# A change to a kernel

A Trainium2 kernel in raw Bass. Each change is traced through the code before it is run; then its result is given, and at the end why.

## The inputs

From the reference program:

~~~python
D_MODEL = 1024
BATCH = 1
SEQ = 256
DEPTH = 2
CHUNK = 64
N_MIXERS = 2
POOL_WINDOWS = (2, 4, 8, 16)
POOL_GROUPS = len(POOL_WINDOWS)
POOL_GW = D_MODEL // POOL_GROUPS
N_HEADS = 16
HEAD_DIM = D_MODEL // N_HEADS
LEFT_CHUNKS = 8
BAND_CHUNKS = LEFT_CHUNKS + 1
BAND = BAND_CHUNKS * CHUNK
REL_CLIP = 256
D_FF = 2816
CONV_W = 3
N_A = (DEPTH + 1) // 2
N_B = DEPTH // 2
EPS = 1e-6
DEPTH_2 = 1
RET_HEADS = 8
RET_DK = 64
RET_DV = 128
RET_CHUNK = 128
ROPE_BASE = 10000.0
SB_HEADS = 8
SB_DH = 64
SB_BLOCK = 128
PEER_HEADS = 8
N_KEYS = 128
N_EXPERTS = N_KEYS * N_KEYS
PEER_TOPK = 16
PEER_DKEY = 256
PEER_CHUNK = 128
RET_QK = RET_HEADS * RET_DK
RET_V = RET_HEADS * RET_DV
SB_W = SB_HEADS * SB_DH
IN_SIZES = (RET_QK, RET_QK, RET_V, RET_V, SB_W, SB_W, SB_W, D_MODEL, D_MODEL)
IN_WIDTH = sum(IN_SIZES)
_drawn_inputs = setup_inputs
def setup_inputs(seed=0):
    out = dict(first_inputs(seed))
    for name, value in second_inputs(seed + 1).items():
        if name != "x":
            out[name + "_2"] = value
    return out
def setup_inputs(seed=0):
    import zlib
    import numpy as np
    out = dict(_drawn_inputs(seed))
    spreads = {}
    factors = {'attn_q_norm': 8.0,
     'attn_k_norm': 8.0,
     'attn_rel_bias': 3.495,
     'ffn_conv_b': 3.16,
     'norm_attn_2': 3.824,
     'ret_q_norm_2': 7.126,
     'ret_k_norm_2': 7.228,
     'ret_group_norm_2': 20.917,
     'sb_q_norm_2': 32.76,
     'sb_k_norm_2': 30.467,
     'norm_ffn_2': 28.128}
    for name, (base, spread) in spreads.items():
        noise = np.random.default_rng([zlib.crc32(name.encode()), seed]).standard_normal(out[name].shape)
        drawn = base * np.exp(spread * noise) if base else spread * noise
        out[name] = __import__('jax').numpy.asarray(drawn.astype(out[name].dtype))
    for name, factor in factors.items():
        out[name] = (out[name] * factor).astype(out[name].dtype)
    return out
~~~

## The kernel

This version passes the check below. Parts that the changes do not touch are left out, as marked.

~~~python
import math
from contextlib import ExitStack
import numpy as np
import concourse.bass as bass
from concourse import mybir
F = mybir.dt.float32
R = mybir.dt.float32r
U32 = mybir.dt.uint32
B16 = mybir.dt.bfloat16
ALU = mybir.AluOpType
ACT = mybir.ActivationFunctionType
AX = mybir.AxisListType.X
T = 256
D = 1024
KD = D // 128
# ... lines 16 to 29 left out
    PCOL[_n] = NPAR
    NPAR += _w
# ... lines 32 to 38 stand in the diff
NCOMMON = 129
def _order():
# ... lines 41 to 51 left out
    for g in (0, 2, 1, 3):
        names.extend(("qk", 4 * g + k) for k in range(4))
    names.extend([("v", k) for k in range(8)] + [("wo", k) for k in range(8)])
# ... lines 55 to 62 stand in the diff
    for m in range(1, 7):
        names.append(("rbr", m))
# ... lines 65 to 73 left out
AT = {name: b for b, name in enumerate(ORDER)}
ENTRY = [0, AT["gate0", 0], AT["qk", 0], AT["gate1", 0], AT["sqk", 0], AT["pq", 0]]
GAIN = ["mix_norm0", "ffn_norm0", "mix_norm1", "ffn_norm1", "norm_attn_2", "norm_ffn_2"]
SECOND = [b + 1 for b in ENTRY[1:]]
ATT, MIX, PQ, UP, WP = AT["qk", 0], AT["sqk", 0], AT["pq", 0], AT["u", 0], AT["w", 0]
NQUAD = T // 4
ROUTED = 42
QUAD = [ROUTED + 13 * i // 10 for i in range(NQUAD)]
QUAD_AT = {c: i for i, c in enumerate(QUAD)}
def low_on_pool(b):
    return PQ + 5 <= b < UP + ROUTED + 2
LOW = []
_made = [0, 0]
# ... lines 87 to 102 stand in the diff
PTR_BANK = (0, 1)
PV_BANK = [4, 5, 2, 3]
# ... lines 105 to 113 stand in the diff
    return 4 * meets_before(c)
def tmg_of(c):
# ... lines 116 to 121 stand in the diff
    return slice(64 * a, 64 * a + 64)
SPANS = ((0, 128), (128, 384))
TURN_SLOT = {27: 0, 42: 1}
def build(nc, wall, par, con, xt, rel, keys, out):
    ctx = ExitStack()
    with ctx:
        def sb(name, shape, dt=F, where=None):
            return (where or ctx).enter_context(nc.sbuf_tensor(name, shape, dt))
        def sem(name):
            return ctx.enter_context(nc.semaphore(name))
        XT = sb("XT", [128, KD, T])
        HH, HL = sb("HH", [128, KD, T], R), sb("HL", [128, KD, T], R)
        RAW = sb("RAW", [128, NRAW, BLK])
        WH, WL = sb("WH", [128, NSPLIT, BLK], R), sb("WL", [128, NSPLIT, BLK], R)
        PAR, COM = sb("PAR", [128, NPAR]), sb("COM", [128, NCOMMON])
        NHALF, ONEC = sb("NHALF", [128, 2, 8]), sb("ONEC", [128, 1])
        RN = sb("RN", [128, T])
        SM = [sb(f"SM{i}", [128, 2]) for i in range(3)]
        bank = [ctx.enter_context(nc.psum_tensor(f"ps{i}", [128, 512], F)) for i in range(8)]
        IDENT, ONE = COM[:, 0:128], COM[:, 128:129]
        def par_col(name, j=0):
            c = PCOL[name] + j
            return PAR[:, c:c + 1]
# ... lines 145 to 160 left out
        with ExitStack() as ph:
# ... lines 162 to 165 left out
            MX, NM, SE, RC = (sb(n, [128, 32], F, ph) for n in ("MX", "NM", "SE", "RC"))
            with ExitStack() as sub:
# ... lines 168 to 175 stand in the diff
            DEC = sb("DEC", [128, 8, 384], F, ph)
            RQ, RK, SQ, SK = (sb(n, [128, 4, T], F, ph) for n in ("RQ", "RK", "SQ", "SK"))
            RV, SV = sb("RV", [128, 2, D], F, ph), sb("SV", [128, 2, 512], F, ph)
            RG, GA, GB = (sb(n, [128, KD, T], F, ph) for n in ("RG", "GA", "GB"))
            SBH, SBL = sb("SBH", [128, 4, T], R, ph), sb("SBL", [128, 4, T], R, ph)
            ZS, LS, NS = (sb(n, [128, 2, 768], F, ph) for n in ("ZS", "LS", "NS"))
            RP = sb("RP", [128, 2, T], F, ph)
            MH, ML = sb("MH", [128, 3, T], R, ph), sb("ML", [128, 3, T], R, ph)
            MS = [[sb(f"MS{k}{i}", [128, 2, 2], F, ph) for i in range(3)] for k in range(2)]
            MT = [sb(f"MT{k}", [2, T], F, ph) for k in range(2)]
            EQ = sb("EQ", [128, 2, 8], F, ph)
            with ExitStack() as sub:
                MNAT, MSQ = (sb(n, [128, 2, 2, 512], F, sub) for n in ("MNAT", "MSQ"))
            RTH, RTL = sb("RTH", [128, KD, T], R, ph), sb("RTL", [128, KD, T], R, ph)
# ... lines 190 to 226 left out
        d_rel = [sem(f"d_rel{i}") for i in range(4)]
        d_dec = [sem(f"d_dec{i}") for i in range(4)]
        d_par, d_con, d_win, d_mid, d_iota, d_key, d_out = (sem(n) for n in (
            "d_par", "d_con", "d_win", "d_mid", "d_iota", "d_key", "d_out"))
        s_blk, s_hi, s_hip, s_lo, s_lop = (sem(n) for n in ("s_blk", "s_hi", "s_hip", "s_lo", "s_lop"))
        s_x, s_hh, s_hl, s_sq, s_sum, s_n1, s_ms, s_pw, s_iv, s_bc, s_rn, s_acc = (sem(n) for n in (
            "s_x", "s_hh", "s_hl", "s_sq", "s_sum", "s_n1", "s_ms", "s_pw", "s_iv", "s_bc", "s_rn", "s_acc"))
        s_const, s_bs, s_xb, s_pn, s_pm = (sem(n) for n in ("s_const", "s_bs", "s_xb", "s_pn", "s_pm"))
        s_v0, s_a1, s_v1, s_cv, s_silu, s_srn, s_v3, s_gh, s_gl = (sem(n) for n in (
            "s_v0", "s_a1", "s_v1", "s_cv", "s_silu", "s_srn", "s_v3", "s_gh", "s_gl"))
        s_ev, s_evn, s_hsum, s_hms, s_hpow, s_hinv, s_htr, s_hrt, s_hsel, s_hfin = (sem(n) for n in (
            "s_ev", "s_evn", "s_hsum", "s_hms", "s_hpow", "s_hinv", "s_htr", "s_hrt", "s_hsel", "s_hfin"))
        s_em, s_nsq, s_nq, s_nred, s_nms, s_npw, s_niv, s_nsc, s_nt, s_nev = (sem(n) for n in (
# ... lines 240 to 247 stand in the diff
        s_xin, s_xn, s_qt, s_pqk, s_scm, s_sc, s_route, s_gt, s_rtr = (sem(n) for n in (
            "s_xin", "s_xn", "s_qt", "s_pqk", "s_scm", "s_sc", "s_route", "s_gt", "s_rtr"))
        s_oh, s_pd, s_pp, s_bt, s_mm, s_mc, s_gel, s_tmg, s_xo = (sem(n) for n in (
# ... lines 251 to 260 left out
        def sync_program(sp):
# ... lines 262 to 266 left out
            for b in range(N_BLOCKS):
# ... lines 268 to 274 left out
                if ATT + 7 <= b < ATT + 23 and (b - ATT - 7) % 4 == 0:
                    g = (b - ATT - 7) // 4
# ... lines 277 to 283 stand in the diff
                    sp.dma_start(SEL1[:, :], con_at("sel1", 8)).then_inc(d_mid, 16)
                if MIX + 14 <= b < MIX + 22 and (b - MIX) % 2 == 0:
                    m = (b - MIX - 14) // 2
# ... lines 287 to 298 left out
        def pool_program(pool):
# ... lines 300 to 302 left out
            def group_power(g):
                pool.wait_ge(s_nms, g + 1)
                pool.tensor_tensor(NR[0][:, g], NR[1][:, g], NHALF[:, :, :], ALU.pow).then_inc(s_npw, 1)
# ... lines 306 to 308 left out
            def high(b):
                pool.wait_ge(d_raw[b % NRAW], 16 * (b // NRAW + 1))
                pool.wait_ge(s_blk, b - NSPLIT + 1)
                pool.tensor_copy(WH[:, b % NSPLIT, :], RAW[:, b % NRAW, :]).then_inc(s_hip, 1)
# ... lines 313 to 330 left out
            for n in range(3, 30):
# ... lines 332 to 334 left out
                if n in (5, 8, 13, 16):
                    group_power({5: 0, 8: 1, 13: 2, 16: 3}[n])
            second(3)
            power(3)
# ... lines 339 to 357 stand in the diff
                low_if_mine(b + 2)
                if high_on_pool(b + 2):
                    high(b + 2)
        def scalar_program(act):
            def high(b):
                act.wait_ge(d_raw[b % NRAW], 16 * (b // NRAW + 1))
                if b >= NSPLIT:
                    act.wait_ge(s_blk, b - NSPLIT + 1)
                act.activation(WH[:, b % NSPLIT, :], RAW[:, b % NRAW, :], ACT.Copy).then_inc(s_hi, 1)
            def enter(r):
                b0 = ENTRY[r]
                def square(m):
                    act.activation(SQN[:, m, :], XT[:, m, :], ACT.Square).then_inc(s_sq, 1)
# ... lines 371 to 442 left out
            def natural(dst, c, two, b):
                act.wait_ge(s_blk, b + 1)
                for t_ in range(2):
                    act.activation(dst[:, t_, 512 * c:512 * c + 512], bank[two[t_]][:, :], ACT.Identity,
                                   scale=SM[0][:, t_:t_ + 1]).then_inc(s_evn, 1)
            ffn(0)
            enter(2)
            def group_squares(g, squares):
                act.wait_ge(s_blk, (ATT if g < 4 else MIX) + NAT_LAST[g] + 1)
                if g >= 2:
                    act.wait_ge(s_nred, g - 1)
                for t_ in range(2):
                    act.activation(squares[:, g % 2, t_, :], bank[NAT_BANK[g][t_]][:, :], ACT.Square).then_inc(s_nsq, 1)
# ... lines 456 to 513 left out
            def stick_copied(m):
                if m >= 2:
                    act.wait_ge(s_zv, m - 1)
                for a in range(2):
                    act.wait_ge(s_z, 2 * m + a + 1)
                    act.activation(ZS[:, m % 2, 384 * a:384 * a + 384], bank[Z_BANK[m][a]][:, 0:384], ACT.Copy,
                                   scale=0.125).then_inc(s_zc, 1)
            def stick_abs(m):
                act.wait_ge(s_zc, 2 * m + 2)
                act.activation(LS[:, m % 2, :], ZS[:, m % 2, :], ACT.Abs).then_inc(s_zb, 1)
            def stick_softplus(two):
# ... lines 525 to 527 left out
                for m in two:
                    act.wait_ge(s_zx, m + 1)
                    act.activation(LS[:, m % 2, :], LS[:, m % 2, :], ACT.Ln, bias=ONEC[:, :]).then_inc(s_zl, 1)
            def stick_exp(m):
                act.wait_ge(s_za, 2 * m + 2)
                act.activation(LS[:, m % 2, :], ZS[:, m % 2, :], ACT.Exp).then_inc(s_ze, 1)
            def stick_high(m):
                act.wait_ge(s_zv, m + 1)
                act.activation(SBH[:, m, :], bank[Z_BANK[m][0]][:, 0:T], ACT.Copy).then_inc(s_sbh, 1)
            def retention_copied(m):
                act.wait_ge(s_u2, m + 1)
                if m >= 2:
                    act.wait_ge(s_rtl, 2 * m - 2)
# ... lines 541 to 546 stand in the diff
                    h = 2 * m + a
# ... lines 548 to 579 stand in the diff
                        retention_copied(m)
                    elif u == 3:
                        retention_centred(m)
                if n == 36:
                    act.wait_ge(s_ev, 8)
                    for k in range(2):
                        act.activation(RG[:, 4 * k:4 * k + 4, :], RG[:, 4 * k:4 * k + 4, :], ACT.Silu).then_inc(s_rgs, 1)
                if n in GATED_SLOT:
                    retention_high(GATED_SLOT[n])
                if n == 44:
# ... lines 590 to 599 stand in the diff
                        act.wait_ge(s_blk, AT["wout", m - 3] + 1)
# ... lines 601 to 671 left out
        def tensor_program(pe):
            def mm(o, l, r, start, stop):
                return pe.matmul(o, l, r, start=start, stop=stop, skip_group_check=True)
# ... lines 675 to 678 left out
            def project(b, o, hi, lo, nk=KD, base=0, per_k=None, half=None, done_k=None):
                wh, wl = WH[:, b % NSPLIT, :], WL[:, b % NSPLIT, :]
                for k in range(nk):
                    if per_k is not None:
                        pe.wait_ge(s_hl, per_k + k + 1)
                    c = slice(base + 128 * k, base + 128 * k + 128)
                    ins = mm3(o, wh[:, c], wl[:, c], hi[:, k, :], lo[:, k, :], k == 0, k == nk - 1)
                    if k == 3 and half is not None:
                        half()
                    if done_k is not None and k < nk - 1:
                        ins.then_inc(done_k, 1)
                return ins
            def block(b, o, hi=HH, lo=HL, per_k=None, half=None, done_k=None):
                wait_low(pe, b)
                project(b, o, hi, lo, KD, 0, per_k, half, done_k).then_inc(s_blk, 1)
# ... lines 694 to 715 left out
            def natural(b, kb, two, per_k=None):
                wait_low(pe, b)
                wh, wl = WH[:, b % NSPLIT, :], WL[:, b % NSPLIT, :]
                for k2 in range(2):
                    if per_k is not None:
                        pe.wait_ge(s_hl, per_k + 2 * kb + k2 + 1)
                    for t_ in range(2):
                        k, c = 2 * kb + k2, slice(512 * k2, 512 * k2 + 512)
                        ins = mm3(bank[two[t_]][:, :], HH[:, k, c128(t_)], HL[:, k, c128(t_)], wh[:, c], wl[:, c],
                                  k == 0, k == KD - 1)
                ins.then_inc(s_blk, 1)
# ... lines 727 to 730 left out
            def norm_spread(r, o):
                pe.wait_ge(s_iv, 4 * r + 4)
                mm(o[:, c128(0)], SM[0][:, 0:1].to_broadcast([128, 128]), IDENT, True, True)
                mm(o[:, c128(1)], SM[0][:, 1:2].to_broadcast([128, 128]), IDENT, True, True).then_inc(s_bc, 1)
# ... lines 735 to 782 left out
            def group_turned(g, nat):
                if g >= 6:
                    pe.wait_ge(s_rr, 4 * (g - 6) + 4)
                    pe.wait_ge(s_nsq, 2 * g + 2)
                elif g in SCALED:
                    pe.wait_ge(s_nsc, 2 * SCALED[g] + 2)
                else:
                    pe.wait_ge(s_nq, g + 2)
                    pe.wait_ge(s_nsq, 2 * g + 2)
# ... lines 792 to 798 stand in the diff
                    ins.then_inc(s_nt, 1)
            def scores(m):
                pe.wait_ge(s_nev, 4 if m < 4 else 8)
                if m:
                    pe.wait_ge(s_bia, 4 * m)
                for a in range(2):
                    o, r = bank[SCO_BANK[a]], head_rows(a)
                    mm(o[:, 0:128], Q[r, m, 0:128], K[r, m, 0:128], True, True)
                    mm(o[:, 128:384], Q[r, m, 128:256], K[r, m, :], True, True).then_inc(s_sco, 1)
# ... lines 808 to 831 left out
            for n in range(31):
# ... lines 833 to 858 left out
                for m in PV_SLOT.get(n, ()):
                    values(m)
            enter(3)
# ... lines 862 to 883 stand in the diff
                    h, r, l2 = 2 * m + a, head_rows(a), LS[:, m % 2, 384 * a:384 * a + 384]
                    mm(o[r, 0:T], SV[:, 0, 64 * h:64 * h + 64], l2[:, 0:T], True, False)
                    ins = mm(o[r, 128:T], SV[:, 1, 64 * h:64 * h + 64], l2[:, T:384], False, True)
                ins.then_inc(s_zv, 1)
            def retention_scores(m):
                pe.wait_ge(s_nev, 16)
                if m == 0:
                    pe.wait_ge(s_sbl, 4)
                else:
                    pe.wait_ge(s_ud, 4 * m)
                for a in range(2):
                    o, r = bank[a], head_rows(a)
                    mm(o[:, 0:T], RK[r, m, 0:128], RQ[r, m, :], True, True)
                    mm(o[:, T:384], RK[r, m, 128:T], RQ[r, m, 128:T], True, True).then_inc(s_u1, 1)
            def retention_values(m):
                pe.wait_ge(s_ud, 4 * m + 4)
# ... lines 900 to 905 stand in the diff
                    ins = mm(bank[2][:, o + 128:o + T], RV[:, 1, c128(h)], st[:, T:384], False, True)
                ins.then_inc(s_u2, 1)
# ... lines 908 to 914 stand in the diff
                pe.wait_ge(s_uq, m + 1)
# ... lines 916 to 921 left out
                ins.then_inc(s_hsum, 1)
            def retention_turn(m):
                pe.wait_ge(s_hinv, 4 * m + 4)
                for k in range(2):
                    ins = pe.transpose(bank[7][0:2, T + 128 * k:T + 128 * k + 128], MS[m % 2][0][:, k, :], IDENT)
# ... lines 927 to 961 stand in the diff
                        pe.wait_ge(s_sbl, 4)
# ... lines 963 to 976 stand in the diff
                    accumulate(b, MH[:, m % 3, :], ML[:, m % 3, :], m == 0)
                else:
                    accumulate_last(b, [(MH[:, m % 3, :], ML[:, m % 3, :]) for m in (6, 7)],
# ... lines 980 to 995 stand in the diff
                    if u == 0:
                        retention_scores(m)
                    elif u == 1:
                        retention_values(m)
                    elif u == 2:
# ... lines 1001 to 1009 stand in the diff
                for m in range(4):
                    ins = mm(bank[k][:, c128(m)], XT[:, 4 * (k % 2) + m, c128(k // 2)], IDENT, m == 0, False)
            ins.then_inc(s_xin, 1)
            def key_scores(q4):
                pe.wait_ge(d_key, 16)
                pe.wait_ge(s_qt, 4 * q4 + 4)
                for t_ in range(2):
                    if q4:
                        pe.wait_ge(s_sc, 2 * q4 - 1 + t_)
                    elif t_ == 0:
                        pe.wait_ge(s_rn, 4)
# ... lines 1021 to 1040 left out
            for l in range(3, 16):
                def half():
# ... lines 1043 to 1046 left out
            for c in range(128):
                def half():
# ... lines 1049 to 1070 left out
        def vector_program(dve):
            def tt(o, a, b, op):
                return dve.tensor_tensor(o, a, b, op)
            def stt(o, a, s, b, op0, op1):
                return dve.scalar_tensor_tensor(out=o, in0=a, scalar=s, in1=b, op0=op0, op1=op1)
# ... lines 1076 to 1091 left out
            def norm_root(r):
                y, ms, rt = SM[2][:, :], SM[1][:, :], SM[0][:, :]
                dve.wait_ge(s_pw, r + 1)
                tt(y, rt, rt, ALU.mult).then_inc(s_iv, 1)
                dve.wait_ge(s_iv, 4 * r + 1)
                tt(y, y, ms, ALU.mult).then_inc(s_iv, 1)
                dve.wait_ge(s_iv, 4 * r + 2)
                dve.tensor_scalar(y, y, -0.5, 1.5, ALU.mult, ALU.add).then_inc(s_iv, 1)
                dve.wait_ge(s_iv, 4 * r + 3)
                tt(rt, rt, y, ALU.mult).then_inc(s_iv, 1)
# ... lines 1102 to 1144 left out
            def norm_taken(r, o):
                dve.wait_ge(s_bc, SPREAD[r] + 1)
                dve.tensor_copy(RN[:, :], o[:, 0:T]).then_inc(s_rn, 1)
                dve.wait_ge(s_rn, SPREAD[r] + 1)
# ... lines 1149 to 1195 left out
            def take(n, o, src):
                dve.wait_ge(s_blk, n + 1)
                tt(o, src[:, 0:T], RN[:, :], ALU.mult).then_inc(s_ev, 1)
            def group_mean(g, squares):
                dve.wait_ge(s_nsq, 2 * g + 2)
                rt, ms, y = (x[:, g] for x in NR)
                dve.tensor_reduce(y, squares[:, g % 2].rearrange("p t (h d) -> p t h d", d=64), AX, ALU.add).then_inc(s_nred, 1)
                dve.wait_ge(s_nred, g + 1)
                dve.wait_ge(s_em, 1 + g // 4)
                stt(ms, y, 1.0 / 64, EM[:, :].unsqueeze(2).to_broadcast([128, 2, 8]), ALU.mult, ALU.add).then_inc(s_nms, 1)
# ... lines 1206 to 1208 left out
            def group_root(g, factor=1.0):
                rt, ms, y = (x[:, g] for x in NR)
                k = g - (g > 6)
                dve.wait_ge(s_npw, k + 1)
                tt(y, rt, rt, ALU.mult).then_inc(s_niv, 1)
                dve.wait_ge(s_niv, 4 * k + 1)
                tt(y, y, ms, ALU.mult).then_inc(s_niv, 1)
                dve.wait_ge(s_niv, 4 * k + 2)
                dve.tensor_scalar(y, y, -0.5 * factor, 1.5 * factor, ALU.mult, ALU.add).then_inc(s_niv, 1)
                dve.wait_ge(s_niv, 4 * k + 3)
                tt(rt, rt, y, ALU.mult).then_inc(s_niv, 1)
                dve.wait_ge(s_niv, 4 * k + 4)
            def heads(ap):
                return ap.rearrange("p (h d) -> p h d", d=64)
            def group_scaled(g, nat, src):
                for t_ in range(2):
                    tt(heads(nat[:, g % 2, t_, :]), heads(src[t_]), NR[0][:, g, t_, :].unsqueeze(2).to_broadcast([128, 8, 64]),
                       ALU.mult).then_inc(s_nsc, 1)
# ... lines 1227 to 1247 left out
            def natural_banks(g):
                return [bank[i][:, :] for i in NAT_BANK[g]]
# ... lines 1250 to 1281 left out
            def stick_terms(m):
                Z, L, N = ZS[:, m % 2, :], LS[:, m % 2, :], NS[:, m % 2, :]
                dve.wait_ge(s_zl, m + 1)
# ... lines 1285 to 1293 stand in the diff
                for a in range(2):
# ... lines 1295 to 1305 stand in the diff
            def tables():
                dve.wait_ge(d_mid, 112)
# ... lines 1308 to 1312 left out
            def rotated(g, t_):
# ... lines 1314 to 1327 left out
            def value_mean(m):
                dve.wait_ge(s_hsum, m + 1)
                sums = bank[7][:, 0:4].rearrange("p (k c) -> p k c", k=2)
                stt(MS[m % 2][1][:, :, :], sums, 1.0 / 128, EQ[:, :, 2 * m:2 * m + 2], ALU.mult, ALU.add).then_inc(s_hms, 1)
            def value_root(m):
                rt, ms, y = (x[:, :, :] for x in MS[m % 2])
                dve.wait_ge(s_hpow, m + 1)
# ... lines 1335 to 1340 left out
                tt(rt, rt, y, ALU.mult).then_inc(s_hinv, 1)
            def value_normed(m):
# ... lines 1343 to 1349 stand in the diff
                    h = 2 * m + a
                    dve.wait_ge(s_u1, h + 1)
# ... lines 1352 to 1354 left out
            def retention_gated(m):
                dve.wait_ge(s_rgs, 2)
                dve.wait_ge(s_hfin, 2 * m + 2)
                for a in range(2):
                    y = LS[:, m % 2, T * a:T * a + T]
                    tt(y, y, RG[:, 2 * m + a, :], ALU.mult).then_inc(s_ug, 1)
                for a in range(2):
                    h, y = 2 * m + a, LS[:, m % 2, T * a:T * a + T]
                    dve.wait_ge(s_rth, h + 1)
                    tt(RTL[:, h, :], y, RTH[:, h, :].bitcast(F), ALU.subtract).then_inc(s_rtl, 1)
            for n in range(3, 71):
                if n == 4:
                    tables()
# ... lines 1368 to 1399 stand in the diff
                if n in RBR_SLOT:
# ... lines 1401 to 1426 stand in the diff
                for m in range(4):
                    u = n - RETENTION - 5 * m
                    if u == 1:
# ... lines 1430 to 1440 stand in the diff
            enter(5)
# ... lines 1442 to 1591 left out
        block = ctx.enter_context(nc.Block())
# ... lines 1593 to 1646 left out
    return np.ascontiguousarray(np.concatenate(cols, axis=1))
# ... lines 1648 to 1651 left out
def _constants():
    c = np.zeros((128, NCON), np.float32)
    def put(name, v):
        o, n = CCOL[name]
        c[:, o:o + n] = v
    p = np.arange(128)
# ... lines 1658 to 1667 stand in the diff
    win = np.zeros((128, 4, 384))
# ... lines 1669 to 1676 left out
    diff = qpos - kpos
    put("decay", np.concatenate([np.where(diff >= 0, np.exp(np.log1p(-np.exp2(-5.0 - h)) * np.maximum(diff, 0)), 0.0)
                                 * 0.125 for h in range(8)], axis=1))
    freqs = (10000.0 ** (-np.arange(32, dtype=np.float32) / 32)).astype(np.float32)
    d = np.arange(128) % 64
    pos = (p[:, None] + 128 * (np.arange(128) // 64)[None, :]).astype(np.float32)
# ... lines 1683 to 1689 stand in the diff
    from concourse.bass_utils import run_bass_kernel_spmd
    i = {n: np.asarray(a) for n, a in inputs.items()}
# ... lines 1692 to 1707 left out
~~~

## The check

Each version is built for the chip and then run in the instruction-level simulator with its race detector on. The run must end, and the outputs must be finite and agree with the reference within bounds. A version can fail by a data race, a semaphore race, a deadlock, NaN or inf, wrong values, a read of memory that it has not written, or a refusal by the build. The simulator fills memory that was never written with NaN and refuses most reads of bytes that still belong to an earlier tile. The race detector takes semaphore waits and drains, with what follows from them, as order. Queue order serves between TensorE's matmuls and transposes, except in the row-tile case below; on another engine it does not order a compute instruction's write after an earlier compute instruction's read, whatever the distance. It also counts as data races, when nothing orders them, two engines on one PSUM bank and 32-partition quadrant, reads included; two matmuls from different row tiles of one tiling mode into one bank and quadrant; and two Pool instructions in which different Q7 cores both read or both write the same 16 partitions, the cores being counted from each operand's start partition. A wait on an engine's compute instruction covers its earlier compute instructions. Most reads of SBUF or PSUM bytes last written under another tensor's name are refused, padding included.

## Change 1, to the kernel above

~~~diff
--- before.py
+++ after.py
@@ -32,7 +32,7 @@
 CCOL = {}
 NCON = 0
 for _n, _w in [("ident", 128), ("one", 1), ("tri", 128), ("ones", 128),
-               ("cen", 128), ("sel1", 512), ("decay", 3072), ("nmask", 384), ("cos", 128), ("sin", 128),
+               ("cen", 128), ("sel1", 512), ("decay", 3072), ("mask", 128), ("cos", 128), ("sin", 128),
                ("win", 1536), ("iota", 128)]:
     CCOL[_n] = (NCON, _w)
     NCON += _w
@@ -55,8 +55,10 @@
     ffn(1)
     names.extend(("sqk", k) for k in range(8))
     names.extend(("sv", k) for k in range(4))
-    names.extend(("rqk", k) for k in range(8))
-    for name in ("rv", "rg", "ga", "gb"):
+    for half in range(2):
+        for name in ("rv", "rqk"):
+            names.extend((name, 4 * half + k) for k in range(4))
+    for name in ("rg", "ga", "gb"):
         names.extend((name, k) for k in range(8))
     names.extend(("sbbr", k) for k in range(4))
     names.append(("rbr", 0))
@@ -87,16 +89,17 @@
 for _b in range(N_BLOCKS):
     _made[low_on_pool(_b)] += 1
     LOW.append((low_on_pool(_b), _made[low_on_pool(_b)]))
+HIGH_MIX = (15, 16, 17, 23, 24, 25, 38, 46, 51, 55)
 def high_on_pool(b):
-    return b in SECOND or ATT + 5 <= b < ENTRY[3] or MIX + 5 <= b < ENTRY[5] or UP + ROUTED + 4 <= b < WP
+    return b in SECOND or ATT + 5 <= b < ENTRY[3] or b - MIX in HIGH_MIX or UP + ROUTED + 4 <= b < WP
 HIGH = []
 _made = [0, 0]
 for _b in range(N_BLOCKS):
     _made[high_on_pool(_b)] += 1
     HIGH.append((high_on_pool(_b), _made[high_on_pool(_b)]))
-NAT_BANK = [(4, 5), (6, 7), (4, 5), (6, 7), (4, 5), (6, 7), (6, 7), (4, 5)]
-NAT_LAST = [3, 7, 11, 15, 3, 7, 15, 19]
-NTR_BANK = [(0, 1), (2, 3), (4, 5), (6, 7), (0, 1), (2, 3), (6, 7), (4, 5)]
+NAT_BANK = [(4, 5), (6, 7), (4, 5), (6, 7), (4, 5), (6, 7), (4, 5), (4, 5)]
+NAT_LAST = [3, 7, 11, 15, 3, 7, 19, 27]
+NTR_BANK = [(0, 1), (2, 3), (4, 5), (6, 7), (0, 1), (2, 3), (4, 5), (2, 3)]
 SCALED = {1: 0, 3: 1, 4: 2, 5: 3}
 SPREAD = {1: 0, 3: 1, 4: 2, 5: 3}
 SCO_BANK = (2, 3)
@@ -105,9 +108,9 @@
 Z_BANK = [(0, 1), (2, 3)] * 2
 SCO_SLOT = {12: 0, 13: 1, 15: 2, 16: 3, 19: 4, 20: 5, 22: 6, 23: 7}
 PV_SLOT = {20: (0, 1), 21: (2, 3), 24: (4, 5), 26: (6,), 27: (7,)}
-STICK_SLOT = {12: (0, 1), 21: (2, 3)}
+STICK_SLOT = {12: (0, 1), 20: (2, 3)}
 RETENTION = 31
-GATED_SLOT = {42: 0, 43: 1, 48: 2, 53: 3}
+GATED_SLOT = {42: 0, 44: 1, 49: 2, 54: 3}
 RBR_SLOT = {57: 0, 58: 1, 60: 2, 62: 3, 64: 4, 66: 5, 68: 6, 69: 7}
 EXP_SLOT = {21: 0, 38: 1}
 def tokens_before(c):
@@ -116,6 +119,8 @@
     return sum(tokens_before(k) > 0 for k in range(c))
 def meets_before(c):
     return sum(at + 2 <= c for at in QUAD)
+def mixer_bank(i):
+    return (6, 4, 5)[i % 3]
 def c128(i):
     return slice(128 * i, 128 * i + 128)
 def head_rows(a):
@@ -168,8 +173,7 @@
                 ANAT, ASQ = (sb(n, [128, 2, 2, 512], F, sub) for n in ("ANAT", "ASQ"))
             AH, AL = sb("AH", [128, KD, T], R, ph), sb("AL", [128, KD, T], R, ph)
         with ExitStack() as ph:
-            NMASK = sb("NMASK", [128, 384], F, ph)
-            TRI, ONES, CEN = (sb(n, [128, 128], F, ph) for n in ("TRI", "ONES", "CEN"))
+            MASK, TRI, ONES, CEN = (sb(n, [128, 128], F, ph) for n in ("MASK", "TRI", "ONES", "CEN"))
             CS, SN = sb("CS", [128, 2, 64], F, ph), sb("SN", [128, 2, 64], F, ph)
             CG, SG = (sb(n, [128, 2, 2, 64], F, ph) for n in ("CG", "SG"))
             SEL1 = sb("SEL1", [8, 512], F, ph)
@@ -240,8 +244,8 @@
             "s_em", "s_nsq", "s_nq", "s_nred", "s_nms", "s_npw", "s_niv", "s_nsc", "s_nt", "s_nev"))
         s_mb, s_sco, s_bia, s_max, s_neg, s_exp, s_rec, s_prob, s_ptr, s_pt, s_pv, s_ah, s_al = (sem(n) for n in (
             "s_mb", "s_sco", "s_bia", "s_max", "s_neg", "s_exp", "s_rec", "s_prob", "s_ptr", "s_pt", "s_pv", "s_ah", "s_al"))
-        s_z, s_zc, s_zb, s_zx, s_zl, s_zn, s_zm, s_zs, s_zt, s_za, s_ze, s_zw, s_zv, s_sbh, s_sbl = (sem(n) for n in (
-            "s_z", "s_zc", "s_zb", "s_zx", "s_zl", "s_zn", "s_zm", "s_zs", "s_zt", "s_za", "s_ze", "s_zw", "s_zv", "s_sbh", "s_sbl"))
+        s_z, s_zc, s_zb, s_zx, s_zl, s_zn, s_zs, s_zt, s_za, s_ze, s_zv, s_sbh, s_sbl = (sem(n) for n in (
+            "s_z", "s_zc", "s_zb", "s_zx", "s_zl", "s_zn", "s_zs", "s_zt", "s_za", "s_ze", "s_zv", "s_sbh", "s_sbl"))
         s_tab, s_rc, s_rs, s_rr, s_u1, s_ud, s_u2, s_uy, s_u3, s_uc, s_uq, s_ug, s_rth, s_rtl = (sem(n) for n in (
             "s_tab", "s_rc", "s_rs", "s_rr", "s_u1", "s_ud", "s_u2", "s_uy", "s_u3", "s_uc", "s_uq", "s_ug", "s_rth", "s_rtl"))
         s_rgs, s_gas, s_gbs, s_sbm, s_rp = (sem(n) for n in ("s_rgs", "s_gas", "s_gbs", "s_sbm", "s_rp"))
@@ -277,7 +281,7 @@
                     sp.dma_start(B[:, 4 * g:4 * g + 4, :], rel[:, 4 * g:4 * g + 4, :]).then_inc(d_rel[g], 16)
                 if b == MIX + 5:
                     sp.wait_ge(s_x, 32)
-                    for name, t in (("nmask", NMASK), ("tri", TRI), ("ones", ONES), ("cen", CEN)):
+                    for name, t in (("mask", MASK), ("tri", TRI), ("ones", ONES), ("cen", CEN)):
                         sp.dma_start(t[:, :], con_at(name)).then_inc(d_mid, 16)
                     for name, t in (("cos", CS), ("sin", SN)):
                         sp.dma_start(t[:, :, :], con_at(name).rearrange("p (t d) -> p t d", t=2)).then_inc(d_mid, 16)
@@ -339,19 +343,17 @@
             ffn(1)
             second(4)
             for n in range(3, 70):
-                high(MIX + n + 2)
-                if n == 5:
+                if n in (5, 8, 29):
+                    group_power({5: 4, 8: 5, 29: 7}[n])
+                if n == 9:
                     power(4)
-                if n in (5, 8, 20):
-                    group_power({5: 4, 8: 5, 20: 7}[n])
+                if high_on_pool(MIX + n + 2):
+                    high(MIX + n + 2)
                 for m in range(4):
-                    u, s = n - RETENTION - 5 * m, m % 2
-                    if u == 3:
-                        pool.wait_ge(s_uc, m + 1)
-                        pool.tensor_tensor(NS[:, s, 0:512], LS[:, s, 0:512], LS[:, s, 0:512], ALU.mult).then_inc(s_uq, 1)
-                    elif u == 5:
+                    if n - RETENTION - 5 * m == 5:
                         pool.wait_ge(s_hms, m + 1)
-                        pool.tensor_tensor(MS[s][0][:, :, :], MS[s][1][:, :, :], NHALF[:, :, 0:2], ALU.pow).then_inc(s_hpow, 1)
+                        pool.tensor_tensor(MS[m % 2][0][:, :, :], MS[m % 2][1][:, :, :], NHALF[:, :, 0:2],
+                                           ALU.pow).then_inc(s_hpow, 1)
             second(5)
             power(5)
             for b in range(PQ + 3, WP):
@@ -541,6 +543,9 @@
                 act.activation(LS[:, m % 2, 0:512], bank[2][:, :], ACT.Copy).then_inc(s_uy, 1)
             def retention_centred(m):
                 act.wait_ge(s_u3, m + 1)
+                if m >= 2:
+                    act.wait_ge(s_hsum, m - 1)
+                act.activation(NS[:, m % 2, 0:512], bank[3][:, :], ACT.Square).then_inc(s_uq, 1)
                 act.activation(LS[:, m % 2, 0:512], bank[3][:, :], ACT.Copy).then_inc(s_uc, 1)
             def retention_high(m):
                 for a in range(2):
@@ -548,32 +553,28 @@
                     act.wait_ge(s_ug, h + 1)
                     act.activation(RTH[:, h, :], LS[:, m % 2, T * a:T * a + T], ACT.Copy).then_inc(s_rth, 1)
             for n in range(3, 71):
-                if n in (4, 8, 16, 20):
-                    group_squares({4: 4, 8: 5, 16: 6, 20: 7}[n], MSQ)
-                if n in (9, 12, 19, 23):
-                    g = {9: 4, 12: 5, 19: 6, 23: 7}[n]
+                if n in (4, 8, 20, 28):
+                    group_squares({4: 4, 8: 5, 20: 6, 28: 7}[n], MSQ)
+                if n in (9, 12, 23, 31):
+                    g = {9: 4, 12: 5, 23: 6, 31: 7}[n]
                     group_taken(g, (SQ, SK, RQ, RK)[g - 4], ("sb_q_norm", "sb_k_norm", None, None)[g - 4])
                 if n == 12:
+                    act.wait_ge(s_iv, 20)
                     natural(SV, 0, (4, 5), MIX + 11)
-                if n == 24:
-                    natural(RV, 0, (6, 7), MIX + 23)
-                if n == 28:
-                    natural(RV, 1, (4, 5), MIX + 27)
+                if n in (16, 24):
+                    natural(RV, n // 24, (6, 7), MIX + n - 1)
+                for m in STICK_SLOT.get(n - 5, ()):
+                    stick_exp(m)
+                for m in STICK_SLOT.get(n - 7, ()):
+                    stick_high(m)
                 if not high_on_pool(MIX + n + 2):
                     high(MIX + n + 2)
-                if n - 1 in STICK_SLOT:
-                    for m in STICK_SLOT[n - 1]:
-                        stick_copied(m)
-                    for m in STICK_SLOT[n - 1]:
-                        stick_abs(m)
+                for m in STICK_SLOT.get(n - 1, ()):
+                    stick_copied(m)
+                for m in STICK_SLOT.get(n - 1, ()):
+                    stick_abs(m)
                 if n - 2 in STICK_SLOT:
                     stick_softplus(STICK_SLOT[n - 2])
-                if n - 6 in STICK_SLOT:
-                    for m in STICK_SLOT[n - 6]:
-                        stick_exp(m)
-                if n - 9 in STICK_SLOT:
-                    for m in STICK_SLOT[n - 9]:
-                        stick_high(m)
                 for m in range(4):
                     u = n - RETENTION - 5 * m
                     if u == 2:
@@ -590,10 +591,10 @@
                     act.wait_ge(s_ev, 16)
                     for k in range(2):
                         act.activation(GA[:, 4 * k:4 * k + 4, :], GA[:, 4 * k:4 * k + 4, :], ACT.Sigmoid).then_inc(s_gas, 1)
-                if n == 52:
-                    act.wait_ge(s_ev, 24)
-                    for k in range(2):
-                        act.activation(GB[:, 4 * k:4 * k + 4, :], GB[:, 4 * k:4 * k + 4, :], ACT.Sigmoid).then_inc(s_gbs, 1)
+                if n in (49, 53):
+                    k = n // 53
+                    act.wait_ge(s_ev, 20 + 4 * k)
+                    act.activation(GB[:, 4 * k:4 * k + 4, :], GB[:, 4 * k:4 * k + 4, :], ACT.Sigmoid).then_inc(s_gbs, 1)
                 if n in RBR_SLOT:
                     m = RBR_SLOT[n]
                     if m >= 3:
@@ -792,7 +793,9 @@
                 if g == 0:
                     pe.wait_ge(s_ms, 3)
                 elif g == 4:
-                    pe.wait_ge(s_rn, 3)
+                    pe.wait_ge(s_ms, 5)
+                elif g == 7:
+                    pe.wait_ge(s_sbl, 4)
                 for i in range(2):
                     for j in range(4):
                         ins = pe.transpose(bank[NTR_BANK[g][i]][:, c128(j)], nat[:, g % 2, j % 2, c128(2 * i + j // 2)], IDENT)
@@ -862,22 +865,26 @@
             ffn(1)
             def stick_scores(m):
                 pe.wait_ge(s_nev, 12)
+                if m == 0:
+                    pe.wait_ge(s_rn, 3)
+                    pe.wait_ge(d_mid, 112)
                 if m >= 2:
                     pe.wait_ge(s_sbl, m - 1)
                 for a in range(2):
                     o, r = bank[Z_BANK[m][a]], head_rows(a)
-                    mm(o[:, 0:T], SK[r, m, 0:128], SQ[r, m, :], True, True)
-                    mm(o[:, T:384], SK[r, m, 128:T], SQ[r, m, 128:T], True, True).then_inc(s_z, 1)
+                    mm(o[:, 0:T], SK[r, m, 0:128], SQ[r, m, :], True, False)
+                    mm(o[:, 0:128], IDENT, MASK[:, :], False, True)
+                    mm(o[:, T:384], SK[r, m, 128:T], SQ[r, m, 128:T], True, False)
+                    mm(o[:, T:384], IDENT, MASK[:, :], False, True).then_inc(s_z, 1)
             def stick_later(m):
-                pe.wait_ge(d_mid, 112)
-                pe.wait_ge(s_zm, m + 1)
+                pe.wait_ge(s_zn, m + 1)
                 for a in range(2):
                     o, n2 = bank[Z_BANK[m][a]], NS[:, m % 2, 384 * a:384 * a + 384]
                     mm(o[:, 0:T], TRI[:, :], n2[:, 0:T], True, False)
                     mm(o[:, 128:T], ONES[:, :], n2[:, T:384], False, False)
                     mm(o[:, T:384], TRI[:, :], n2[:, T:384], False, True).then_inc(s_zt, 1)
             def stick_values(m):
-                pe.wait_ge(s_zw, m + 1)
+                pe.wait_ge(s_ze, m + 1)
                 pe.wait_ge(s_evn, 6)
                 o = bank[Z_BANK[m][0]]
                 for a in range(2):
@@ -900,6 +907,8 @@
                 pe.wait_ge(s_evn, 8 if m < 2 else 10)
                 if m:
                     pe.wait_ge(s_uy, m)
+                if m >= 2:
+                    pe.wait_ge(s_hfin, 2 * m - 2)
                 for a in range(2):
                     h, o, st = 2 * m + a, T * a, ZS[:, m % 2, 384 * a:384 * a + 384]
                     mm(bank[2][:, o:o + T], RV[:, 0, c128(h)], st[:, 0:T], True, False)
@@ -908,7 +917,7 @@
             def retention_centre(m):
                 pe.wait_ge(s_uy, m + 1)
                 if m:
-                    pe.wait_ge(s_hfin, 2 * m)
+                    pe.wait_ge(s_uc, m)
                 mm(bank[3][:, :], CEN[:, :], LS[:, m % 2, 0:512], True, True).then_inc(s_u3, 1)
             def retention_sums(m):
                 pe.wait_ge(s_evn, 10)
@@ -927,35 +936,35 @@
                 ins.then_inc(s_htr, 1)
             def retention_spread(m):
                 pe.wait_ge(s_hrt, m + 1)
-                for a in range(2):
-                    ins = mm(bank[3][:, T * a:T * a + T], SEL1[0:2, c128(a)], MT[m % 2][0:2, :], True, True)
+                pe.wait_ge(s_uy, min(m + 2, 4))
+                for a in range(2):
+                    ins = mm(bank[2][:, T * a:T * a + T], SEL1[0:2, c128(a)], MT[m % 2][0:2, :], True, True)
                 ins.then_inc(s_hsel, 1)
             for n in range(71):
                 b = MIX + n
                 if n < 8:
                     natural(b, n % 4, NAT_BANK[4 + n // 4], 32 if n < 4 else None)
-                elif n < 12:
+                elif n < 28:
                     if n == 8:
                         pe.wait_ge(s_nsc, 6)
                         pe.wait_ge(s_nsq, 10)
-                    natural(b, n - 8, (4, 5))
-                elif n < 20:
-                    if n == 12:
+                    elif n == 12:
                         pe.wait_ge(s_nsc, 8)
-                    elif n == 16:
-                        pe.wait_ge(s_evn, 6)
-                    natural(b, n % 4, NAT_BANK[6 if n < 16 else 7])
-                elif n < 28:
-                    if n % 4 == 0:
-                        pe.wait_ge(s_nev, 14 if n == 20 else 16)
-                    natural(b, n % 4, (6, 7) if n < 24 else (4, 5))
+                    elif n in (16, 20):
+                        pe.wait_ge(s_evn, 6 if n == 16 else 8)
+                    elif n == 24:
+                        pe.wait_ge(s_nev, 14)
+                    natural(b, n % 4, (6, 7) if n // 4 in (3, 5) else (4, 5))
                 elif n < 52:
                     i = n - 28
-                    if i < 3:
-                        pe.wait_ge(s_evn, 8 if i == 2 else 10)
+                    if i == 0:
+                        pe.wait_ge(s_evn, 10)
+                    elif i < 3:
+                        pe.wait_ge(s_nsq, 14 + i)
+                        pe.wait_ge(s_rr, 4 + 2 * i)
                     else:
                         pe.wait_ge(s_ev, i - 2)
-                    block(b, bank[4 + i % 3][:, 0:T])
+                    block(b, bank[mixer_bank(i)][:, 0:T])
                 elif n < 56:
                     wait_low(pe, b)
                     if n == 52:
@@ -963,14 +972,14 @@
                     for g in range(2):
                         i = 24 + 2 * (n - 52) + g
                         pe.wait_ge(s_ev, i - 2)
-                        project(b, bank[4 + i % 3][:, 0:T], SBH, SBL, 4, 512 * g).then_inc(s_blk if g else s_sbm, 1)
+                        project(b, bank[mixer_bank(i)][:, 0:T], SBH, SBL, 4, 512 * g).then_inc(s_blk if g else s_sbm, 1)
                 elif n in (56, 57, 59, 61, 63, 65, 67, 68):
                     m = RBR_SLOT[n + 1]
                     i = 32 + m
                     if m == 0:
                         pe.wait_ge(s_rtl, 8)
                     pe.wait_ge(s_ev, i - 2)
-                    block(b, bank[4 + i % 3][:, 0:T], RTH, RTL)
+                    block(b, bank[mixer_bank(i)][:, 0:T], RTH, RTL)
                 elif n < 70:
                     m = 5 if n == 69 else (n - 58) // 2
                     pe.wait_ge(s_gl, 2 * JF + m + 1)
@@ -980,16 +989,16 @@
                                     [(s_gl, 2 * JF + 7), (s_gl, 2 * JF + 8)])
                 if n == 4:
                     norm_sum(4, bank[0])
-                if n == 5:
-                    norm_spread(4, bank[1])
-                if n in (8, 11, 18, 22):
-                    group_turned({8: 4, 11: 5, 18: 6, 22: 7}[n], MNAT)
+                if n in (8, 11, 22, 30):
+                    group_turned({8: 4, 11: 5, 22: 6, 30: 7}[n], MNAT)
+                if n == 10:
+                    pe.wait_ge(s_nev, 10)
+                    norm_spread(4, bank[0])
                 for m in STICK_SLOT.get(n, ()):
                     stick_scores(m)
-                for s in (4, 5):
-                    if n - s in STICK_SLOT:
-                        stick_later(STICK_SLOT[n - s][s - 4])
-                for m in STICK_SLOT.get(n - 8, ()):
+                for m in STICK_SLOT.get(n - 4, ()):
+                    stick_later(m)
+                for m in STICK_SLOT.get(n - 6, ()):
                     stick_values(m)
                 for m in range(4):
                     u = n - RETENTION - 5 * m
@@ -1001,9 +1010,9 @@
                         retention_centre(m)
                     elif u == 4:
                         retention_sums(m)
-                    elif u == 5:
+                    elif u == 6:
                         retention_turn(m)
-                    elif u == 6:
+                    elif u == 7:
                         retention_spread(m)
             enter(5)
             for k in range(4):
@@ -1285,9 +1294,6 @@
                 if m >= 2:
                     dve.wait_ge(s_zv, m - 1)
                 stt(N, Z, 0.0, L, ALU.max, ALU.add).then_inc(s_zn, 1)
-                dve.wait_ge(s_zn, m + 1)
-                n2 = N.rearrange("p (a c) -> p a c", a=2)
-                tt(n2, n2, NMASK[:, :].unsqueeze(1).to_broadcast([128, 2, 384]), ALU.mult).then_inc(s_zm, 1)
                 stt(Z, Z, 0.0, L, ALU.min, ALU.subtract).then_inc(s_zs, 1)
             def stick_added(m):
                 dve.wait_ge(s_zs, m + 1)
@@ -1295,11 +1301,6 @@
                     z = ZS[:, m % 2, 384 * a:384 * a + 384]
                     dve.wait_ge(s_zt, 2 * m + a + 1)
                     tt(z, z, bank[Z_BANK[m][a]][:, 0:384], ALU.add).then_inc(s_za, 1)
-            def stick_weights(m):
-                l2 = LS[:, m % 2, :].rearrange("p (a c) -> p a c", a=2)
-                dve.wait_ge(s_ze, m + 1)
-                stt(l2, l2, -1.0, NMASK[:, :].unsqueeze(1).to_broadcast([128, 2, 384]), ALU.mult,
-                    ALU.mult).then_inc(s_zw, 1)
             def stick_low(m):
                 dve.wait_ge(s_sbh, m + 1)
                 tt(SBL[:, m, :], bank[Z_BANK[m][0]][:, 0:T], SBH[:, m, :].bitcast(F), ALU.subtract).then_inc(s_sbl, 1)
@@ -1343,7 +1344,7 @@
                 dve.wait_ge(s_hsel, m + 1)
                 for a in range(2):
                     o = LS[:, m % 2, T * a:T * a + T]
-                    stt(o, o, par_col("group_norm", 2 * m + a), bank[3][:, T * a:T * a + T], ALU.mult, ALU.mult).then_inc(s_hfin, 1)
+                    stt(o, o, par_col("group_norm", 2 * m + a), bank[2][:, T * a:T * a + T], ALU.mult, ALU.mult).then_inc(s_hfin, 1)
             def retention_decayed(m):
                 dve.wait_ge(d_dec[m], 16)
                 for a in range(2):
@@ -1368,32 +1369,39 @@
                 if n == 5:
                     norm_mean(4, bank[0])
                     eps_of_x(4)
-                if n in (8, 16, 20):
-                    group_mean({8: 5, 16: 6, 20: 7}[n], MSQ)
-                if n in (16, 17, 20, 21):
-                    rotated(6 + (n >= 20), n % 4)
-                for s in (5, 6):
-                    if n - s in STICK_SLOT:
-                        stick_added(STICK_SLOT[n - s][s - 5])
+                if n in (5, 8, 20, 29):
+                    group_mean({5: 4, 8: 5, 20: 6, 29: 7}[n], MSQ)
+                if n in (7, 10):
+                    g = 4 + n // 10
+                    group_root(g)
+                    group_scaled(g, MNAT, natural_banks(g))
+                if n == 10:
+                    norm_root(4)
+                if n == 11:
+                    norm_taken(4, bank[0])
+                if n in (20, 21, 28, 29):
+                    rotated(6 + (n >= 28), n % 4)
+                for m in STICK_SLOT.get(n - 5, ()):
+                    stick_added(m)
                 for c in (n - 1,):
                     b = MIX + c
                     if 28 <= c < 52:
                         i = c - 28
-                        take(b, (RG, GA, GB)[i // 8][:, i % 8, :], bank[4 + i % 3])
+                        take(b, (RG, GA, GB)[i // 8][:, i % 8, :], bank[mixer_bank(i)])
                     elif 52 <= c < 56:
-                        dve.wait_ge(s_gbs, 2)
+                        dve.wait_ge(s_gbs, 1 if c < 54 else 2)
                         for g in range(2):
                             m = 2 * (c - 52) + g
                             if g:
                                 dve.wait_ge(s_blk, b + 1)
                             else:
                                 dve.wait_ge(s_sbm, c - 51)
-                            tt(GB[:, m, :], GB[:, m, :], bank[4 + (24 + m) % 3][:, 0:T], ALU.mult).then_inc(s_ev, 1)
+                            tt(GB[:, m, :], GB[:, m, :], bank[mixer_bank(24 + m)][:, 0:T], ALU.mult).then_inc(s_ev, 1)
                     elif n in RBR_SLOT:
                         m = RBR_SLOT[n]
                         r = RP[:, m % 2, :]
                         dve.wait_ge(s_blk, b + 1)
-                        tt(r, GA[:, m, :], bank[4 + (32 + m) % 3][:, 0:T], ALU.mult).then_inc(s_ev, 1)
+                        tt(r, GA[:, m, :], bank[mixer_bank(32 + m)][:, 0:T], ALU.mult).then_inc(s_ev, 1)
                         dve.wait_ge(s_ev, 32 + m + 1)
                         tt(r, r, GB[:, m, :], ALU.add).then_inc(s_rp, 1)
                 low_if_mine(MIX + n + 2)
@@ -1401,26 +1409,14 @@
                     m = RBR_SLOT[n]
                     dve.wait_ge(s_gh, 2 * JF + m + 1)
                     tt(ML[:, m % 3, :], RP[:, m % 2, :], MH[:, m % 3, :].bitcast(F), ALU.subtract).then_inc(s_gl, 1)
-                if n == 5:
-                    group_mean(4, MSQ)
-                    norm_root(4)
-                if n == 6:
-                    norm_taken(4, bank[1])
-                if n in (7, 10):
-                    g = 4 + n // 10
-                    group_root(g)
-                    group_scaled(g, MNAT, natural_banks(g))
-                if n == 18:
+                if n == 22:
                     dve.wait_ge(s_nms, 7)
                     dve.tensor_scalar(EQ[:, :, :], NR[1][:, 6], EPS, None, ALU.mult).then_inc(s_em, 1)
-                if n == 23:
+                if n == 31:
                     group_root(7)
-                for s in (3, 4):
-                    if n - s in STICK_SLOT:
-                        stick_terms(STICK_SLOT[n - s][s - 3])
+                for m in STICK_SLOT.get(n - 3, ()):
+                    stick_terms(m)
                 for m in STICK_SLOT.get(n - 7, ()):
-                    stick_weights(m)
-                for m in STICK_SLOT.get(n - 9, ()):
                     stick_low(m)
                 if n in GATED_SLOT and n < 43:
                     retention_gated(GATED_SLOT[n])
@@ -1430,11 +1426,12 @@
                         retention_decayed(m)
                     elif u == 5:
                         value_mean(m)
+                    elif u == 6:
                         value_root(m)
-                    elif u == 6:
+                    elif u == 7:
                         dve.wait_ge(s_htr, m + 1)
                         dve.tensor_copy(MT[m % 2][:, :], bank[7][0:2, T:2 * T]).then_inc(s_hrt, 1)
-                    elif u == 7:
+                    elif u == 8:
                         value_normed(m)
                 if n in GATED_SLOT and n >= 43:
                     retention_gated(GATED_SLOT[n])
@@ -1658,10 +1655,10 @@
     t = np.arange(T)
     put("ident", np.eye(128))
     put("one", 1.0)
-    put("ones", 1.0)
+    put("ones", -1.0)
     col = np.arange(512)[None, :]
     put("sel1", p[:, None] == col // 128)
-    put("tri", p[:, None] > p[None, :])
+    put("tri", np.where(p[:, None] > p[None, :], -1.0, 0.0))
     put("cen", np.eye(128) - 1.0 / 128)
     put("iota", p[None, :])
     now, then = t[None, :], p[:, None]
@@ -1683,7 +1680,7 @@
     ang = (pos * freqs[d % 32][None, :]).astype(np.float32).astype(np.float64)
     put("cos", np.cos(ang))
     put("sin", np.where(d < 32, 1.0, -1.0)[None, :] * np.sin(ang))
-    put("nmask", -1.0 * (diff > 0))
+    put("mask", np.where(p[:, None] < p[None, :], 0.0, -1e30))
     return c
 def kernel(**inputs):
     import concourse.bacc as bacc
~~~

### Trace

1. Hunks in order.
 - Constants: `nmask` 384 wide becomes `mask` 128 wide.
 - `_order`: rv and rqk are interleaved in fours.
 - `HIGH_MIX` splits the high copies between Pool and ACT; `NAT_BANK` changes for group 6, `NAT_LAST` and `NTR_BANK` for groups 6 and 7.
 - `STICK_SLOT` moves its second pair to 20, and `GATED_SLOT` shifts. `mixer_bank` is new.
 - SBUF: NMASK (1536 bytes) becomes MASK (512 bytes). Semaphores s_zm and s_zw go.
 - Sync: the DMA now loads MASK.
 - Pool: the high copies are conditional, and the square of the centred values leaves.
 - ACT: `retention_centred` squares bank 3; slots move; the GB sigmoid is split.
 - PE: waits in `group_turned`, masks added in `stick_scores`, `stick_later` on s_zn, `stick_values` on s_ze, retention spread in bank 2, block banks.
 - DVE: `stick_terms` loses a wait and a multiply, `stick_weights` goes, slots move.
 - Host: `ones` and `tri` are negated, `mask` holds 0 or -1e30.

2. Block order. MIX offsets are sqk 0-7, sv 8-11, rv 12-15, rqk 16-19, rv 20-23, rqk 24-27. On PE, `(6, 7) if n // 4 in (3, 5) else (4, 5)` gives sv (4,5), rv (6,7), rq (4,5), rv (6,7), rk (4,5). `NAT_LAST` 19 and 27 match. On ACT, `natural(RV, n // 24, (6, 7), MIX + n - 1)` takes c=0 after block 15 and c=1 after block 23. s_evn reaches 6, 8, 10. PE at n=20 waits for evn 8 before rewriting banks 6 and 7. This closes.

3. High copies. Pool takes listed b at n=b-2, and ACT takes the rest through `if not high_on_pool(MIX + n + 2)`. Both go through increasing b, so the counts in HIGH stay monotone. Does ACT at n=17 block itself? `stick_exp` needs s_za from DVE n=17, which needs s_zt from PE n=16. Block 16 there needs its high copy from Pool n=14 and its low from DVE n=14. `stick_later` needs s_zn from DVE n=15 and s_zl from ACT n=14. No edge returns to ACT n=17.

4. Norm 4. `norm_spread(4, bank[0])` at n=10 follows `pe.wait_ge(s_nev, 10)`, so group 4's turned data in banks 0 and 1 has been taken. `norm_root(4)` brings s_iv to 20, which ACT awaits before scaling SV. `stick_scores(0)` waits for s_rn 3, so bank 0 has been copied by `norm_taken`. These close.

5. Mask arithmetic. On the diagonal blocks the sum gets -1e30, scaled by 0.125 to -1.25e29. The softplus part is ln(1+0)=0, so N = max(Z,0)+L = 0. Z stays near -1.25e29 and its Exp is 0. Rows p<col keep their score, which is the old `diff > 0`. `tri` and `ones` at -1 replace the -1 of nmask in N, and the old double negative in the weights is gone. Columns 128:256 hold keys 0-127 against later queries, so they need no mask. Values agree and stay finite.

6. Mask matmuls. `mm(o[:, 0:T], ..., True, False)` sets the bits of columns 0:256, and IDENT with MASK adds on 0:128. The next start clears the bank's bits but not its data, sets the bits of 256:384, and the mask adds there. The Trainium skill's PSUM page states that `first_mm` clears bits only, so the finished columns survive. The 64-row and 128-row matmuls share rows and are not two row tiles of one mode. MASK is loaded by one of seven d_mid transfers, 7*16=112, and PE waits for 112 first.

7. `stick_terms` as it now stands, m=0: `dve.wait_ge(s_zl, m + 1)`, then `stt(N, Z, 0.0, L, ALU.max, ALU.add).then_inc(s_zn, 1)`, then at once `stt(Z, Z, 0.0, L, ALU.min, ALU.subtract).then_inc(s_zs, 1)`. The first reads ZS[:, 0, :]; the second writes the same 768 columns. Does anything order that write after that read? The removed lines held `dve.wait_ge(s_zn, m + 1)`, which waited for the first stt before the in-place multiply and so also before the write to Z. No wait or drain remains between the two. The check's rule says queue order on an engine other than TensorE does not order a write after an earlier read, at any distance. The Trainium skill's VectorE page describes the DRAIN as a start-to-start gap, not a data-visibility fence, so it is no substitute. For m=2 the wait `s_zv, m - 1` stands before both instructions and does not separate them. The race is present for all four m, if that rule applies here.

8. Do later waits repair it? `stick_added` waits on s_zs, after the write, and PE waits on s_zn for its own read of NS. Neither precedes the second stt. The question of step 7 ends in a likely fault.

9. Stick buffers elsewhere. `stick_copied(2)` writes ZS[0] after s_zv 1, which follows s_ze 1 and so `stick_exp(0)`. `stick_scores(2)` waits for s_sbl 1, past the last reader of bank 0. These close.

10. Retention. `retention_centred` increments s_uq before the Copy that increments s_uc. Is LS ordered before `value_normed`? For m<3, spread waits for s_uy m+2, an ACT instruction later than the Copy. For m=3 that is only 4, but DVE takes low copies and GB products in n=50 to 54. `dve.wait_ge(s_gbs, 1 if c < 54 else 2)` reaches 2 only at n=55, while s_gbs 1 is issued at ACT n=49 after `retention_centred`'s position is uncertain. The low of MIX+52 rests on an ACT high copy from n=50; its wait is in left-out lines, so this place stays undecided. Bank 2: values(2) at n=42 waits for s_hfin 2 (DVE n=39) and spread(1) at n=43 waits for s_uy 3. Bank 2 closes.

11. Weighing. Order of blocks, masks, banks and signs hold up. The certain fault, if the rule of step 7 applies here, is the unordered write of ZS after its read in `stick_terms`, present on every schedule at the first stick pair and ahead of the undecided place in step 10. The forecast is a data race on ZS between two VectorE instructions, reported before any output comparison.

Verdict before the run: it fails with a data race (chance of passing: 6 in 100).

### Result

The version failed with a data race.

~~~text
PsumBankConflict: PSUM bank conflict (core 0): DVE READ(ps4) and the earlier Activation READ(ps4) both use PSUM bank 4, partitions 0-31, and nothing orders them: the earlier instruction is Activation instruction #542 and engine DVE is only synchronized with Activation instructions through #541.
Prior Instruction I-2906 : ACT Activation wait:S[s_nred]>=6 out=[dt.float32@MSQ_set+1024:[[2048, 128], [1, 512]]] in=[dt.float32@ps4_set:[[512, 128], [1, 512]], 0, 1, 0] func=ActivationFunctionType.Square  update:S[s_nsq]++1
Current Instruction I-18998 : DVE TensorTensor wait:S[s_rr]>=4 out=[dt.float32@GB_set:[[2048, 128], [1, 512]]] in=[dt.float32@ps4_set:[[512, 128], [1, 512]], dt.float32@CG_set+128:[[256, 128], [0, 8], [1, 64]]] op=AluOpType.mult  update:S[s_rc]++1
~~~

## Trying a fix

The message names DVE's first product of `rotated(7, 0)` (CG_set+128, S[s_rr]>=4) and Activation #542, the group 7 Square of the same bank 4 (MSQ_set+1024, S[s_nred]>=6). `group_squares(7)` runs at n=28. On DVE, `group_mean(7)`, whose wait makes s_nsq reach 16, moved to n=29, while `rotated(7, 0)` runs at n=28; both readers therefore start from block 27 alone. Group 6 has both calls at n=20 in the safe order. The repair can put the s_nsq wait before the first rotation. Calling `group_mean(7)` at n=28 restores the order that group 6 has and covers both banks. As a precaution for the trace's step 7, the patch also puts a wait on `s_zn` after the first stt, before the write of ZS in `stick_terms`.

~~~diff
--- before.py
+++ after.py
@@ -1295,4 +1295,5 @@
                     dve.wait_ge(s_zv, m - 1)
                 stt(N, Z, 0.0, L, ALU.max, ALU.add).then_inc(s_zn, 1)
+                dve.wait_ge(s_zn, m + 1)
                 stt(Z, Z, 0.0, L, ALU.min, ALU.subtract).then_inc(s_zs, 1)
             def stick_added(m):
@@ -1370,6 +1371,6 @@
                     norm_mean(4, bank[0])
                     eps_of_x(4)
-                if n in (5, 8, 20, 29):
-                    group_mean({5: 4, 8: 5, 20: 6, 29: 7}[n], MSQ)
+                if n in (5, 8, 20, 28):
+                    group_mean({5: 4, 8: 5, 20: 6, 28: 7}[n], MSQ)
                 if n in (7, 10):
                     g = 4 + n // 10
~~~

DVE now passes s_nsq 16 before it reads bank 4 or 5 for group 7, and s_zn m+1 before it overwrites ZS. The squares need only block 27 and s_nred 6, so the earlier wait closes no cycle; Pool still takes s_nms 8 at n=29. No count changes. Step 10's open place closes too, since s_gbs 1 follows the last centred copy on ACT. The left-out lines and a further hidden conflict remain the risk. Chance of passing: 80 in 100.

The patched version passed the check.

The pass confirms the patch, though not on a chip. Moving `group_mean(7)` cures the conflict and orders slightly more than it needs: the first rotation waits for both squares, where `s_nsq` 15 covers bank 4. The `s_zn` wait adds order that no run shows to be needed: the failure names no ZS. "block 27 alone" is false: the Square also waits for `s_nred` 6, the rotation for `s_rr` 4.

## Why change 1 failed

The deciding rule is in the check and on the Trainium skill's PSUM page: two engines on one bank and quadrant conflict, reads included. Before the change, `group_mean` and `rotated` for group 7 both fell at n=20, mean first. The page reports PSUM_COLLISION and mostly wrong data for overlapping ScalarE and VectorE reads, so on a chip the results could be wrong whenever the two overlap (not run).

The trace in hindsight. The forecast named a fault other than the one reported. Step 7 decided it, blaming ZS: "The race is present for all four m". Step 11 repeats it as "The certain fault", but the failure names bank 4. No printed wait separates the two instructions of step 7, yet the failing run had executed them for all four m, at n=15 and n=23, before its report at n=28 and reported no race on ZS, so the claim does not hold in the check. The patched version adds the `s_zn` wait, so its pass alone does not settle that claim. Step 11's statement that the banks "hold up" is false for bank 4.

Step 1 covered the `group_mean` and `rotated` moves only with "slots move", and no later step compared n=28 with n=29. Step 10 wrongly left `value_normed(3)` open, calling the position of `retention_centred` uncertain. The printed lines settle it: ScalarE runs `retention_centred(3)` at n=49 before the sigmoid that brings `s_gbs` to 1, and VectorE waits for that at n=53, before `value_normed(3)` at n=54.

To carry over. When a slot table moves a PSUM reader, check that a wait still orders it against the other engine's reader; if that wait sits in another call, the call must still come first, unless some other chain of waits gives the order. Here `group_mean(7)` at n=29 had fallen behind `rotated(7, 0)` at n=28.
